# A change to a kernel

A Trainium2 kernel in Tile. Each change is traced through the code before it is run; then its result is given, and at the end why.

## The inputs

From the reference program:

~~~python
D_MODEL = 1024
BATCH = 1
SEQ = 256
DEPTH = 2
MLA_HEADS = 8
MLA_Q_RANK = 512
MLA_KV_RANK = 256
MLA_NOPE = 128
MLA_ROPE = 64
MLA_V = 128
ROPE_THETA = 10000.0
Q_BLOCK = 128
NSA_HEADS = 16
NSA_GROUPS = 4
NSA_DK = 96
NSA_DV = 64
CMP_LEN = 32
CMP_STRIDE = 16
SEL_BLOCK = 64
SEL_TOPN = 16
WINDOW = 512
NSA_Q_BLOCK = 64
N_BRANCH = 3
FORCE = 1e6
REL_BUCKETS = 32
REL_MAX_DIST = 128
D_FF = 2816
N_EXPERTS = 8
TOP_K = 2
D_FF_EXPERT = 3584
MOE_BLOCK = 256
LN_EPS = 1e-5
RMS_EPS = 1e-6
kernel_name = 'hybrid_mla_nsa_deepnorm_moe'
~~~

The reference program's inputs, by name, type and shape:

~~~text
x: float32 [1, 256, 1024]
mla_w_in: float32 [1, 1024, 832]
mla_q_norm: float32 [1, 512]
mla_w_q_up: float32 [1, 512, 1536]
mla_kv_norm: float32 [1, 256]
mla_w_kv_up: float32 [1, 256, 2048]
mla_w_out: float32 [1, 1024, 1024]
nsa_w_in: float32 [1, 1024, 3504]
nsa_cmp_pe_k: float32 [1, 32, 96]
nsa_cmp_w1_k: float32 [1, 32, 96, 96]
nsa_cmp_w2_k: float32 [1, 96, 96]
nsa_cmp_pe_v: float32 [1, 32, 64]
nsa_cmp_w1_v: float32 [1, 32, 64, 64]
nsa_cmp_w2_v: float32 [1, 64, 64]
nsa_w_out: float32 [1, 1024, 1024]
rel_bias: float32 [32, 16]
ffn_w_gate: float32 [1, 1024, 2816]
ffn_w_up: float32 [1, 1024, 2816]
ffn_w_down: float32 [1, 2816, 1024]
moe_w_router: float32 [1, 1024, 8]
moe_w_gate: float32 [1, 8, 1024, 3584]
moe_w_up: float32 [1, 8, 1024, 3584]
moe_w_down: float32 [1, 8, 3584, 1024]
ln_mix_g: float32 [2, 1024]
ln_mix_b: float32 [2, 1024]
ln_ffn_g: float32 [2, 1024]
ln_ffn_b: float32 [2, 1024]
~~~

## The kernel

This version passes the check below. Parts that the changes do not touch are left out, as marked.

~~~python
import math
from collections import deque
from contextlib import ExitStack
import concourse.bass as bass
import concourse.tile as tile
from concourse import mybir
F32 = mybir.dt.float32
F32R = mybir.dt.float32r
I32 = mybir.dt.int32
AF = mybir.ActivationFunctionType
ALU = mybir.AluOpType
AX = mybir.AxisListType
# ... lines 13 to 18 left out
FE = 3584
FF = 2816
NJ = FE // 512
def body(tc, a, out, tap=None, upto=9):
# ... lines 23 to 25 left out
    ctx.enter_context(tc.manual_schedule(engines={mybir.EngineType.PE}))
    man = ctx.enter_context(ExitStack())
    man.enter_context(tc.manual_schedule(engines={mybir.EngineType.DVE, mybir.EngineType.Activation, mybir.EngineType.Pool}))
    cp = ctx.enter_context(tc.tile_pool(name="const", bufs=1))
    st = ctx.enter_context(tc.tile_pool(name="stream", bufs=1))
    xp = ctx.enter_context(tc.tile_pool(name="xs", bufs=1))
# ... lines 32 to 35 left out
    def nm(p):
        uid[0] += 1
        return f"{p}{uid[0]}"
    def f(ap):
        return ap.bitcast(F32)
# ... lines 41 to 47 left out
    def slot(pool_, tag, bufs=1):
        return lambda: pool_.tile([128, 2048], F32, tag=tag, bufs=bufs, name=nm("raw"))
# ... lines 50 to 86 left out
    def split_half(raw, i, own=None, later=False, done=None, n_=None):
# ... lines 88 to 98 left out
        def rest():
            (pool if later == "pool" else dve).tensor_tensor(lo[:, :h], src, f(hi[:, :h]), op=ALU.subtract)
            if done:
                done()
# ... lines 103 to 109 left out
        def w(k, c0=0, c1=None):
            return tuple(t[:, k % (na // 2), c0:nb if c1 is None else c1] for t in parts[k // (na // 2)])
# ... lines 112 to 121 left out
    plan, chunks, halves, ring, nload, last_in = [], {}, deque(), deque(), [0], {}
# ... lines 123 to 130 left out
    def add(key, src, shape, uses, own=None, auto=True, where="raw"):
# ... lines 132 to 140 left out
        chunks[key] = c
        halves.extend([(c, 0), (c, 1)])
    def fetch(c):
        assert all(z.whole[1] for z in c.prev), c.key
        c.raw = load(c.src, c.shape, c.where)
# ... lines 146 to 153 left out
    def pump(n=1, later=False):
        for _ in range(n):
            if not halves:
                return
            c, i = halves[0]
            if c.raw is None or c.blocked:
                return
            if c.own is None:
                if not free:
                    if ring[0][0].uses[ring[0][1]] > 0:
                        return
                    free.append(ring.popleft()[2])
                    if len(free) + len(ring) > ring_n[0]:
                        given.append(free.pop())
                        continue
                n_ = free.popleft()
                ring.append((c, i, n_))
            elif i == 0:
                c.own = c.own()
            halves.popleft()
            def done(c=c, i=i):
                c.whole[i] = True
                loads()
            c.parts[i] = split_half(c.raw, i, c.own, later, done, None if c.own else n_)
# ... lines 178 to 180 left out
        def w(k, c0=0, c1=None):
            i = k // (na // 2)
            while c.parts[i] is None:
                m = len(halves)
                pump()
                assert len(halves) < m, (key, k, halves[0][0].key, ring[0][0].key if ring else None)
            if not c.whole[i]:
                flush()
            c.uses[i] -= 1
            assert c.uses[i] >= 0, key
            return tuple(t[:, k % (na // 2), c0:nb if c1 is None else c1] for t in c.parts[i])
        return w
    ring_n, given = [HL], []
    auto = [True]
    def mm3(o, l, r, first, last):
        lh, ll = l
        rh, rl = r
        pe.matmul(o, lh, rh, start=first, stop=False)
        pe.matmul(o, lh, rl, start=False, stop=False)
        pe.matmul(o, ll, rh, start=False, stop=last)
        if auto[0]:
            pump()
    def sl(pair, *ix):
        return pair[0][ix], pair[1][ix]
    def now(thunks):
        for th in thunks:
            th()
    fq = deque()
    def fill(n):
        for _ in range(min(n, len(fq))):
            fq.popleft()()
    C = cp.tile([128, a["consts"].shape[1]], F32, name="consts")
    sp.dma_start(C[:, 0:128], a["consts"][:, 0:128])
    x0 = xp.tile([128, 2, D], F32, tag="xna", bufs=1, name="x0")
# ... lines 215 to 225 left out
    def own_x():
        return [xp.tile([128, 2048], F32R, tag=z, bufs=1, name=nm("wox")) for z in ("xTh", "xTl")]
# ... lines 228 to 230 left out
        return [xo.tile([128, 2048], F32R, tag="xe", bufs=2, name=nm("woe")) for _ in range(2)]
    def own_m():
        return [ep.tile([128, 2048], F32R, tag=z, bufs=1, name=nm("wom")) for z in ("y", "s2")]
# ... lines 234 to 239 left out
    for kp in range(4):
        add(("mo", kp), *rows(a["mla_w_out"][0], kp), 4, own_x if kp == 1 else None)
    def add_gu(i, own=None):
        for q, w in (("g", wg), ("u", wu)):
            add((q, i), w[:, :, i * 256:(i + 1) * 256], (8, 256), 8, own if q == "g" else None)
    def add_d(i, own=None):
        add(("d", i), *rows(a["ffn_w_down"][0], i), 4, own)
# ... lines 247 to 253 left out
    add(("vs",), wn[:, :, 2560:2816], (8, 256), 8)
    for i in range(2):
        add(("vg", i), wn[:, 4 * i:4 * i + 4, 3200:3504], (4, 304), 4, None if i else own_e)
# ... lines 257 to 259 left out
    cols = [(k, c, c0 + 128 * c) for k, c0, n in cols for c in range(n)]
    for i in range(0, len(cols), 2):
        for j, (k, c, c0) in enumerate(cols[i:i + 2]):
            ctile[k, c] = i // 2, j
        add(("ct", i // 2), [wn[:, :, c0:c0 + 128] for _, _, c0 in cols[i:i + 2]], (16, 128), 8)
    if len(cols) % 2:
        c = plan[-1]
        c.uses[1], c.whole[1] = 0, True
        halves.pop()
    for kp in range(4):
        add(("no", kp), *rows(a["nsa_w_out"][0], kp), 4, own_x if kp == 1 else None,
            where=["xnb", "lng", "raw", "raw"][kp])
    def moe_src(key):
        k, e, j, i = key[:4]
        if k == "md":
            if key[4:]:
# ... lines 276 to 279 left out
        v = a["moe_w_gate" if k == "mg" else "moe_w_up"][0, e].rearrange("(k p) n -> p k n", p=128)
        return v[:, 4 * i:4 * i + 4, j * 512:(j + 1) * 512], (4, 512)
    def moe_keys():
        prev = None
        for e in range(E):
            for j in range(NJ):
                for k in ("mg", "mu"):
                    yield from ((k, e, j, i) for i in range(2))
                if prev:
                    yield from (("md", *prev, i) for i in range(2))
                prev = e, j
        yield from (("md", *prev, i, 1) for i in range(2))
    first = [["four"] * 2] * 4 + ["raw"] * 5 + ["s1", "xe", "xTh", "xTl", "xna", "xe", "s2", "x3Tl", ["whi", "wlo"]]
    then = ["raw"] * 5 + ["s1", "xTh", "xTl", "xna", "s2", "x3Tl", ["whi", "wlo"]]
    keys = list(moe_keys())
    seq = first + then * 4 + (then + ["x3Th"]) * 30
    for n, key in enumerate(keys):
# ... lines 297 to 299 left out
        add(key, *moe_src(key), 4 if n < 4 else 2, own_m if n == 0 else None, auto=n >= len(first), where=where)
# ... lines 301 to 307 left out
    ident = off["ident"]
    trim = off["tri"]
    utri = off["utri"]
    iota = off["iota"]
# ... lines 312 to 322 left out
    def bc_load(g, b, p=None, tag="lng"):
        t = (p or xp).tile([128, 2, D], F32, tag=tag, bufs=1, name=nm("lng"))
# ... lines 325 to 327 left out
    def new_xT():
        return (xp.tile([128, 8, 256], F32R, tag="xTh", bufs=1, name=nm("xTh")),
                xp.tile([128, 8, 256], F32R, tag="xTl", bufs=1, name=nm("xTl")))
    def evac2(hi, lo, src, hv=None):
        act.copy(hi, src)
        dve.tensor_tensor(lo, src, f(hi), op=ALU.subtract)
    def transpose_x(xn, xT, t, kk, bank=None):
        p = (bank or pT)()
        for i in range(4):
            k = 4 * kk + i
            pe.transpose(p[:, i * 128:(i + 1) * 128], xn[:, t, k * 128:(k + 1) * 128], ident)
        evac2(*(z[:, 4 * kk:4 * kk + 4, t * 128:(t + 1) * 128] for z in xT), p.rearrange("p (k n) -> p k n", k=4))
    def rpow(o, i):
        pool.tensor_tensor(o, i, nhalf.to_broadcast(list(i.shape)) if i.shape[-1] > 1 else nhalf, op=ALU.pow)
    H = [slice(0, 512), slice(512, 1024)]
    def ln_sums():
        return xp.tile([128, 16], F32, tag="lnst", bufs=2, name=nm("lnst"))
    def ln_scr():
        return xp.tile([128, 512], F32, tag="lnsc", bufs=1, name=nm("lnsc"))
    def ln_square(sm, r, hf, scr):
        if hf == 0:
            dve.tensor_scalar(sm[:, 2:3], sm[:, 0:1], -2.0 / D, None, op0=ALU.mult)
        act.activation(scr, r[:, H[hf]], AF.Square, bias=sm[:, 2:3], accum_out=sm[:, 3 + hf:4 + hf])
    def ln_mean(sm):
        dve.tensor_scalar(sm[:, 5:6], sm[:, 0:1], sm[:, 1:2], -1.0 / D, op0=ALU.add, op1=ALU.mult)
        act.activation(sm[:, 6:7], sm[:, 5:6], AF.Square, bias=sm[:, 2:3], scale=-1.0)
    def ln_rstd(sm):
        dve.tensor_scalar(sm[:, 7:8], sm[:, 3:4], sm[:, 4:5], 1.0 / D, op0=ALU.add, op1=ALU.mult)
        dve.tensor_scalar(sm[:, 7:8], sm[:, 7:8], sm[:, 6:7], LN_EPS, op0=ALU.subtract, op1=ALU.add)
        rpow(sm[:, 8:9], sm[:, 7:8])
    def ln_gain(sm, r, z, g, hf):
        dve.scalar_tensor_tensor(z[:, H[hf]], r[:, H[hf]], sm[:, 5:6], g[:, H[hf]], op0=ALU.add, op1=ALU.mult)
    def ln_out(sm, z, b, hf):
        dve.scalar_tensor_tensor(z[:, H[hf]], z[:, H[hf]], sm[:, 8:9], b[:, H[hf]], op0=ALU.mult, op1=ALU.add)
    def ln_tile(xr, hsrc, xn, t, g, b):
        r = xn[:, t, :]
        sm = ln_sums()
        def s1():
            scr = ln_scr()
            for i, c in enumerate(H):
                dve.scalar_tensor_tensor(r[:, c], xr[:, t, c], ALPHA, hsrc[i], op0=ALU.mult, op1=ALU.add,
# ... lines 369 to 382 left out
    for kk in range(2):
        for t in range(2):
            transpose_x(x0, xT, t, kk, pT if kk else pA)
        pump(1)
# ... lines 387 to 392 left out
    def latent(j, k):
        o = krp[:64, :256] if j == 6 else lat[j][:, :256]
        mm3(o, get("win", k // 2)(k % 2, j * 128, min(j * 128 + 128, 832)), sl(xT, slice(None), k), k == 0, k == 7)
# ... lines 396 to 398 left out
    pump(2)
    auto[0] = False
    p = pT()
    pe.transpose(p[:, :6], gn, ident[:6, :6])
    dve.tensor_copy(gq, p[:, :6])
    for j in (6, 0, 1, 2, 3, 4, 5):
        for k in (6, 7):
            latent(j, k)
        if j == 6:
            act.copy(krl, krp[:64, :256])
# ... lines 409 to 412 left out
        dve.scalar_tensor_tensor(lT[1][:, j, :], p, gq[:, j:j + 1], f(lT[0][:, j, :]), op0=ALU.mult, op1=ALU.subtract)
        j0 = 4 * (j // 4)
        if j > j0:
            dve.tensor_tensor(sq[:, j0, :], sq[:, j0, :], sq[:, j, :], op=ALU.add)
    pump(3)
# ... lines 418 to 423 left out
    def q_rope(t):
        p = pA()
        for k in range(4):
            mm3(p, sl(lT, slice(None), k, slice(t * 128, t * 128 + 128)), get("qr")(k), k == 0, k == 3)
        pqr.append(p)
    def q_heads(c):
        def go(i2):
            p = pA()
            for i in range(2):
                for k in range(4):
                    mm3(p[:, i * 256:(i + 1) * 256], get("q", c)(k, (2 * i2 + i) * 128, (2 * i2 + i) * 128 + 128),
                        sl(lT, slice(None), k), k == 0, k == 3)
            return p, 4 * c + 2 * i2
        def put(p, h0):
            dve.tensor_tensor(qn[:, h0:h0 + 2, :], p.rearrange("p (i n) -> p i n", i=2),
                              rbc[:, 0, None, :].to_broadcast([128, 2, 256]), op=ALU.mult)
# ... lines 440 to 443 left out
    def rope_k():
# ... lines 445 to 447 left out
        dve.tensor_tensor(tm[:, :, 0, :], krv[:, :, 1, :], nsin, op=ALU.mult)
        dve.tensor_tensor(tm[:, :, 1, :], krv[:, :, 0, :], sin, op=ALU.mult)
        for t in range(2):
            dve.tensor_tensor(kc_[:, t], krv[:, t], cos[:, t, None, :].to_broadcast([128, 2, 32]), op=ALU.mult)
        for c in range(2):
            dve.tensor_tensor(kr2[:, :, c, :], kc_.rearrange("p t h n -> p t (h n)"),
                              tm.rearrange("p t h n -> p t (h n)"), op=ALU.add)
    def rope_kT():
        p = pT()
        for t in range(2):
            pe.transpose(p[:, t * 128:(t + 1) * 128], kr2[:, t].rearrange("p c n -> p (c n)"), ident)
        act.copy(krT, p[:, :256])
    rt = {}
    def rope_q(t):
# ... lines 462 to 465 left out
        dve.tensor_tensor(t1.rearrange("p (h n) -> p h n", h=16), qr[:, t, :].rearrange("p (h n) -> p h n", h=16),
                          cos[:, t, None, :].to_broadcast([128, 16, 32]), op=ALU.mult)
        dve.tensor_tensor(t2v[:, :, 0, :], qv[:, :, 1, :], nsin[:, t, None, :].to_broadcast([128, 8, 32]), op=ALU.mult)
        dve.tensor_tensor(t2v[:, :, 1, :], qv[:, :, 0, :], sin[:, t, None, :].to_broadcast([128, 8, 32]), op=ALU.mult)
        dve.tensor_tensor(t1, t1, t2, op=ALU.add)
        rt[t] = t1
    def rope_qT(t):
        p = pT()
        for c in range(4):
            pe.transpose(p[:, c * 128:(c + 1) * 128], rt[t][:, c * 128:(c + 1) * 128], ident)
        act.copy(qrT[:, :, t * 128:(t + 1) * 128], p.rearrange("p (c n) -> p c n", c=4))
    def kv_heads(c):
        def keys(hp):
            p = pA()
            for i in range(2):
                for k in range(2):
                    mm3(p[:, i * 256:(i + 1) * 256], get("kv", c)(k, (2 * hp + i) * 256, (2 * hp + i) * 256 + 128),
                        sl(lT, slice(None), 4 + k), k == 0, k == 1)
            h0 = 4 * c + 2 * hp
            dve.tensor_tensor(kn[:, h0:h0 + 2, :], p.rearrange("p (i n) -> p i n", i=2),
                              rbc[:, 1, None, :].to_broadcast([128, 2, 256]), op=ALU.mult)
        def vals(t):
            p = pA()
            for k in range(2):
                mm3(p.rearrange("p (i n) -> p i n", i=4), sl(lT, slice(None), 4 + k, slice(t * 128, t * 128 + 128)),
# ... lines 491 to 499 left out
    for q, (n, s2) in enumerate(((512.0, 192.0), (256.0, 1.0))):
        dve.tensor_scalar(rnat[:, q, :], psn[:, 2 * q:2 * q + 2], s2 / n, s2 * RMS_EPS, op0=ALU.mult, op1=ALU.add)
# ... lines 502 to 504 left out
    for t in range(2):
        pe.transpose(p[:, t * 64:(t + 1) * 64], krl[:, t * 128:(t + 1) * 128], ident[:64, :64])
    act.copy(kr, p[:, :128].rearrange("p (t n) -> p t n", t=2))
# ... lines 508 to 513 left out
    for q in range(2):
        for t in range(2):
            dve.tensor_scalar(dg[:, q, t, :], ident, rnat[:, q, t:t + 1], None, op0=ALU.mult)
    go, put = q_heads(0)
    pump(2)
# ... lines 519 to 522 left out
    act.copy(rbc, p.rearrange("p (q n) -> p q n", q=2))
    pq.append(go(1))
# ... lines 525 to 532 left out
    pump(2)
# ... lines 534 to 537 left out
    pump(2)
    g_ln, b_ln = bc_load(a["ln_mix_g"][0], a["ln_mix_b"][0])
    oT = tuple(xo.tile([128, 8, 256], F32R, tag="xe", bufs=2, name=nm("oT")) for _ in range(2))
    x1 = xp.tile([128, 2, D], F32, tag="xnb", bufs=1, name="x1")
    aS = {}
    BL = ((0, 0, 128), (1, 128, 256))
    def att_s(h0):
        ps = [pB(), pB()]
        for t, c0, nk in BL:
            for i, p in enumerate(ps):
                pe.matmul(p[:, c0:c0 + nk], qn[:, h0 + i, t * 128:t * 128 + 128], kn[:, h0 + i, :nk], start=True, stop=False)
            for i, p in enumerate(ps):
                c = slice(64 * i, 64 * i + 64)
                pe.matmul(p[:, c0:c0 + nk], qrT[c, h0 // 2, t * 128:t * 128 + 128], krT[c, :nk], start=False, stop=True)
        for i, p in enumerate(ps):
            sm_ = mp.tile([128, 384], F32, tag="s", bufs=3, name=nm("s"))
            nmx = mp.tile([128, 4], F32, tag="nmx", bufs=3, name=nm("nmx"))
            for t, c0, nk in BL:
                dve.tensor_tensor_reduce(sm_[:, c0:c0 + nk], p[:, c0:c0 + nk], trim[:, 256 - nk:], -1.0, 3e38,
                                         ALU.add, ALU.min, nmx[:, t:t + 1])
                act.activation(sm_[:, c0:c0 + nk], sm_[:, c0:c0 + nk], AF.Exp, bias=nmx[:, t:t + 1], scale=-1.0,
                               accum_out=nmx[:, 2 + t:3 + t])
            aS[h0 + i] = sm_, nmx
    def att_d(h):
# ... lines 562 to 564 left out
        for t, c0, nk in BL:
            dve.tensor_scalar(sm_[:, c0:c0 + nk], sm_[:, c0:c0 + nk], nmx[:, t:t + 1], None, op0=ALU.mult)
    def att_t(h):
        sm_, _ = aS.pop(h)
        p = pT()
        for b in range(3):
            pe.transpose(p[:, b * 128:(b + 1) * 128], sm_[:, b * 128:(b + 1) * 128], ident)
        pt_ = mp.tile([128, 384], F32, tag="pt", bufs=2, name=nm("ptT"))
        act.copy(pt_, p[:, :384])
        aS[h, 1] = pt_
    def att_v(h):
# ... lines 576 to 579 left out
        evac2(oT[0][:, h, :], oT[1][:, h, :], p[:, :256])
    def accum(acc, t, w, lhs, kp, nk, kks=(0, 1)):
        if acc[t] is None:
            acc[t] = [pA(), pA()]
        for kk in kks:
            k = 2 * kp + kk
            for hf in range(2):
                mm3(acc[t][hf], lhs(k, t * 128, t * 128 + 128), w(kk, hf * 512, hf * 512 + 512), k == 0, k == nk - 1)
    acc = [None, None]
    def cut(pair):
        return lambda k, c0, c1: (pair[0][:, k, c0:c1], pair[1][:, k, c0:c1])
    def wo(t, kp, kks=(0, 1)):
        accum(acc, t, get("mo", kp), cut(oT), kp, 8, kks)
    chunks["mo", 1].blocked = False
# ... lines 594 to 599 left out
    for h in range(8):
# ... lines 601 to 605 left out
        pump(2)
# ... lines 607 to 618 left out
    fp = fl.enter_context(tc.tile_pool(name="ffn", bufs=1))
    chunks["g", 0].blocked = chunks["g", 1].blocked = False
    wo(1, 1, (1,))
    pump(2)
    wo(0, 3)
    L = [ln_tile(x0, acc[t], x1, t, g_ln, b_ln) for t in range(2)]
    now(L[0])
    wo(1, 2)
    pump(2, 'pool')
# ... lines 628 to 641 left out
    pump(1)
    now(L[1][2:])
    pump(1)
# ... lines 645 to 648 left out
    def nat(q, i, t, ks=range(8)):
        if (i, t) not in pn:
            pn[i, t] = pB() if i == 0 else pA()
        c0 = 256 * (q == "u")
        for k in ks:
            mm3(pn[i, t][:, c0:c0 + 256], sl(xT, slice(None), k, slice(t * 128, t * 128 + 128)), get(q, i)(k),
                k == 0, k == 7)
    hn = {}
    def nat_h(i, t):
        p = pn.pop((i, t))
        sg = fp.tile([128, 256], F32, tag="sg", bufs=2, name=nm("sg"))
        hn[i, t] = fp.tile([128, 256], F32, tag="hh0", bufs=4, name=nm("hh"))
        act.activation(sg, p[:, :256], AF.Silu)
        dve.tensor_tensor(hn[i, t], sg, p[:, 256:], op=ALU.mult)
    def nat_T(i):
        hT = h_tiles()
        for t in range(2):
            p = pT()
            for c in range(2):
                pe.transpose(p[:, c * 128:(c + 1) * 128], hn[i, t][:, c * 128:(c + 1) * 128], ident)
            evac2(*(z[:, :, t * 128:(t + 1) * 128] for z in hT), p[:, :256].rearrange("p (c n) -> p c n", c=2))
        return hT
# ... lines 671 to 679 left out
    auto[0] = True
# ... lines 681 to 695 left out
    def ffn_gu(i):
        hT = h_tiles()
        pp = [(pT if i % 2 else pB)() for _ in range(2)]
        for q in range(2):
            for c in range(2):
                for k in range(8):
                    mm3(pp[c][:, q * 256:(q + 1) * 256], get("gu"[q], i)(k, c * 128, c * 128 + 128),
                        sl(xT, slice(None), k), k == 0, k == 7)
        for c in range(2):
            p = pp[c]
            sg = fp.tile([128, 256], F32, tag="sg", bufs=2, name=nm("sg"))
            hh = fp.tile([128, 256], F32, tag="hh", bufs=2, name=nm("hh"))
            act.activation(sg, p[:, :256], AF.Silu)
            dve.tensor_tensor(hh, sg, p[:, 256:], op=ALU.mult)
            evac2(hT[0][:, c, :], hT[1][:, c, :], hh)
        return hT
    acc = [None, None]
    hTs = {}
    def dn(t, i):
        accum(acc, t, get("d", i), lambda k, c0, c1: tuple(z[:, k % 2, c0:c1] for z in hTs[i]), i, FF // 128)
    hTs[0] = nat_T(0)
    for i in range(2, NP):
        if i == NP - 1:
            chunks["d", NP - 3].blocked = chunks["d", NP - 2].blocked = False
            chunks["vg", 0].blocked = False
# ... lines 721 to 723 left out
        if i == 4:
            p = pT()
            pe.matmul(p[:16, :384], rb, ohb, start=True, stop=True)
            act.copy(bv, p[:16, :384])
# ... lines 728 to 731 left out
    x2 = xp.tile([128, 2, D], F32, tag="xna", bufs=1, name="x2")
    auto[0] = False
    dn(0, NP - 2)
    dn(0, NP - 1)
    pump(5)
    L = [ln_tile(x1, acc[t], x2, t, g_ln, b_ln) for t in range(2)]
# ... lines 738 to 741 left out
    def dn_last(kk):
        accum(acc, 1, get("d", NP - 1), lambda k, c0, c1: tuple(z[:, k % 2, c0:c1] for z in hTs[NP - 1]), NP - 1,
              FF // 128, (kk,))
    dn_last(0)
    pump(1)
# ... lines 747 to 757 left out
    tp = ctx.enter_context(tc.tile_pool(name="four", bufs=1))
    def four(dt=F32):
        return tp.tile([128, 1024], dt, tag="four", bufs=4, name=nm("four"))
# ... lines 761 to 766 left out
    def ev(dst, src, scale=None):
        alt[0] ^= 1
        if alt[0]:
            act.activation(dst, src, AF.Copy, scale=1.0 if scale is None else scale)
        elif scale is None:
            dve.tensor_copy(dst, src)
        else:
            dve.tensor_scalar(dst, src, scale, None, op0=ALU.mult)
    def t_tile(key, c, p, ks=range(8)):
        i, j = ctile[key, c]
        for k in ks:
            mm3(p, get("ct", i)(8 * j + k), sl(xT, slice(None), k), k == 0, k == 7)
    def heads_T(key, put, scale=None, eng=None):
        S = {}
        def go(c, q):
# ... lines 782 to 784 left out
            t_tile(key, c, p[:, :256], (2 * q, 2 * q + 1))
            b = 0
            while q == 3 and b < 128:
                h, ro = divmod(c * 128 + b, 96)
                n_ = min(96 - ro, 128 - b, {0: 128, 32: 32, 64: 64, 96: 32}[b], {0: 128, 32: 32, 64: 64}[ro])
                if eng is act or eng is None and c != 1:
# ... lines 791 to 795 left out
    def nat_part(S, t, w, n, ks):
        if t not in S:
            S[t] = pA()
        for k in ks:
            mm3(S[t][:, :n], sl(xT, slice(None), k, slice(t * 128, t * 128 + 128)), w(k), k == 0, k == 7)
    def put_vg(t, p):
        ev(vsw[:, t, 1, :], p[:, :256])
        act.activation(ig[:, t, :], p[:, 256:304], AF.Exp, scale=-1.0)
        dve.tensor_scalar(ig[:, t, :], ig[:, t, :], 1.0, None, op0=ALU.add)
# ... lines 805 to 818 left out
    auto[0] = True
# ... lines 820 to 834 left out
    wr = xp.tile([128, 512], F32, tag="lnsc", bufs=1, name="wr")[:, :64].rearrange("p (k e) -> p k e", k=8)
    pool.dma_start(wr, a["moe_w_router"][0].rearrange("(k p) e -> p k e", p=128))
    act.copy(wrs[:, :, 0:8], wr)
# ... lines 838 to 844 left out
    pe.transpose(p[:96, :32], pe_n[:, :96], ident[:32, :32])
    pe.transpose(p[:64, 32:64], pe_n[:, 96:], ident[:32, :32])
    act.copy(pek, p[:96, :32])
    act.copy(pev, p[:64, 32:64])
    w1k = [four()[:96, :768].rearrange("p (l e) -> p l e", l=8) for _ in range(4)]
# ... lines 850 to 860 left out
    hv = xp.tile([128, 512], F32, tag="lnsc", bufs=1, name="hv")[:64].rearrange("p (g i n) -> p g i n", g=4, i=4)
    pool.memset(hv, 0.0)
    pool.memset(kcmpT, 0.0)
    def cmp_x(srcT, pe_t, dd, nc_):
        nl_ = 32 // nc_
        X = ce.tile([128, nl_, 4, 15], F32, name=nm("X"))
        for c in range(nc_):
            for g in range(4):
                base = srcT[:, g, :]
                win = bass.AP(tensor=base.tensor, offset=base.offset + c, ap=[base.ap[0], [nc_, nl_], [16, 15]])
                dve.tensor_tensor(X[c * dd:(c + 1) * dd, :, g, :], win,
                                  pe_t[:, c::nc_, None].to_broadcast([dd, nl_, 15]), op=ALU.add)
        return X
    def cmp_hidden(X, w1, dd, nc_, dst):
# ... lines 875 to 882 left out
        act.copy(h, p[:dd, :60])
        dve.tensor_tensor(u, h, h, op=ALU.mult)
        dve.tensor_scalar(u, u, 0.044715, 1.0, op0=ALU.mult, op1=ALU.add)
        dve.tensor_tensor(u, u, h, op=ALU.mult)
        act.activation(u, u, AF.Exp, scale=-2.0 * math.sqrt(2.0 / math.pi))
        dve.tensor_scalar(u, u, 1.0, None, op0=ALU.add)
        dve.reciprocal(u, u)
        hv3, uv3 = (z.rearrange("p (g n) -> p g n", g=4) for z in (h, u))
        dve.tensor_tensor(dst, hv3, uv3, op=ALU.mult)
# ... lines 892 to 897 left out
    qg, th = q_group(0)
    now(th)
# ... lines 900 to 908 left out
    act.copy(kcmpT[:, :, :15], p[:96, :60].rearrange("p (g n) -> p g n", g=4))
    T = [four().rearrange("p (h n) -> p h n", h=4) for _ in range(4)]
# ... lines 911 to 925 left out
    def cmp_s(g):
# ... lines 927 to 930 left out
        for t in range(2):
            pv = p[:, 64 * t:64 * t + 64].rearrange("p (h n) -> p h n", h=4)
            nv, j0 = (15, 31) if t else (7, 159)
            dve.tensor_tensor(s[:, t, :, :nv], pv[:, :, :nv], T[g][:, :, j0:j0 + 16 * (nv - 1) + 1:16],
                              op=ALU.add)
# ... lines 936 to 941 left out
    def cmp_d(g):
# ... lines 943 to 946 left out
        for t in range(2):
            dve.tensor_tensor(s[:, t], s[:, t], cmask[:, t, None, :].to_broadcast([128, 4, 16]), op=ALU.mult)
        dve.tensor_reduce(m0, s8, axis=AX.X, op=ALU.add)
        dve.scalar_tensor_tensor(m[:, 0], m[:, 0], 1e-30, igv[:, :, 4 * g:4 * g + 4, 0], op0=ALU.max, op1=ALU.mult)
        dve.reciprocal(m1, m0)
        dve.tensor_tensor(pc.rearrange("p t h n -> p (t h) n")[:, :, :16], s8,
                          m1[:, :, None].to_broadcast([128, 8, 16]), op=ALU.mult)
    def cmp_t(g):
        p = pT()
        for t in range(2):
            pe.transpose(p[:, t * 128:(t + 1) * 128], pc[:, t].rearrange("p h n -> p (h n)"), ident)
        aC[g] = lp.tile([128, 256], F32, tag="pcT", bufs=2, name=nm("pcT"))
        act.copy(aC[g], p[:, :256])
    th = heads_T("kw", lambda h: kswT[:, h, 1, :])
    now(th[:4])
    cmp_mm(0, qg, 0)
    cmp_mm(0, qg, 1)
    now(th[4:6])
# ... lines 965 to 967 left out
    now(th[6:9])
    cmp_d(0)
    now(th[9:])
# ... lines 971 to 973 left out
    for i in range(4):
        act.copy(vcmp[32 * i:32 * i + 32, :, i, :], p[32 * i:32 * i + 32, :256].rearrange("p (g n) -> p g n", g=4))
# ... lines 976 to 978 left out
    def nsa_s(g, i, t, qT):
# ... lines 980 to 984 left out
        m = lp.tile([128, 4], F32, tag="nm", bufs=4, name=nm("nm"))
        for b in range(2):
            c = slice(b * nk, (b + 1) * nk)
            dve.tensor_tensor_reduce(s[:, c], p[:, c], T[g][:, i, 256 - nk:], -1.0, 3e38, ALU.add, ALU.min, m[:, b:b + 1])
            act.activation(s[:, c], s[:, c], AF.Exp, bias=m[:, b:b + 1], scale=-1.0, accum_out=m[:, 2 + b:3 + b])
        return s, m
    def nsa_d(g, i, t, sm):
        s, m = sm
        h, nk = 4 * g + i, 128 * (t + 1)
        dve.scalar_tensor_tensor(m[:, 0:2], m[:, 2:4], 1e-30, igv[:, t, h, 1:3], op0=ALU.max, op1=ALU.mult)
        dve.reciprocal(m[:, 2:4], m[:, 0:2])
        for b in range(2):
            c = slice(b * nk, (b + 1) * nk)
            dve.tensor_scalar(s[:, c], s[:, c], m[:, 2 + b:3 + b], None, op0=ALU.mult)
    def nsa_t(t, sm, eng):
# ... lines 1000 to 1002 left out
        for b in range(nb):
            pe.transpose(p[:, b * 128:(b + 1) * 128], s[:, b * 128:(b + 1) * 128], ident)
        sT = lp.tile([128, 512], F32, tag="sT", bufs=4, name=nm("sT"))
        (dve.tensor_copy if eng is dve else act.copy)(sT[:, :nb * 128], p[:, :nb * 128])
        return sT
    O, late = {}, []
    def nsa_v(g, i, t, sTs):
# ... lines 1010 to 1020 left out
        if i == 3:
            late.append((g, t))
    def nsa_o(g, t):
        k0 = 2 * (g % 2)
        evac2(*(z[:, k0:k0 + 2, t * 128:(t + 1) * 128] for z in oT[g // 2]),
              O.pop((g, t))[:, :256].rearrange("p (c n) -> p c n", c=2))
    def xe_tile():
        return xo.tile([128, 2048], F32R, tag="xe", bufs=2, name=nm("xe"))
    oT = []
    for _ in range(2):
        x = xe_tile()
        oT.append(tuple(z.rearrange("p (c n) -> p c n", c=4) for z in (x[:, :1024], x[:, 1024:])))
    acc = [None, None]
    def wo(t, kp, kks=(0, 1)):
        accum(acc, t, get("no", kp), lambda k, c0, c1: tuple(z[:, k % 4, c0:c1] for z in oT[k // 4]), kp, 8, kks)
    steps = [(g, 2 * c + q, t) for g in range(4) for c in range(2) for t in range(2) for q in range(2)]
    aS, aT = {}, {}
    LS, LT = 2, 4
    NS = len(steps)
    auto[0] = False
    for n in range(NS + LT):
        if n < NS:
            g, i, t = steps[n]
            if n % 8 == 0:
                if g > 0:
                    qg = qn_
                if g < 3:
                    qn_, th = q_group(g + 1)
                    fq.extend(th)
                else:
                    chunks["no", 1].blocked = False
                    fq.extend([lambda t=t, kp=kp, kk=kk: wo(t, kp, (kk,)) for t, kp in ((0, 0), (0, 1), (0, 2))
                               for kk in range(2)])
            aS[n] = nsa_s(g, i, t, qg)
        if 0 <= n - 1 < NS:
            nsa_d(*steps[n - 1], aS[n - 1])
        if n in (0, 1, 5, 8, 11, 15, 16, 18, 19, 20, 21, 23, 24, 25, 26, 27, 28, 30, 31, 32, 33, 34, 35):
            pump(1, True)
        if n == 28:
            g_ln, b_ln = bc_load(a["ln_mix_g"][1], a["ln_mix_b"][1])
        fill((2, 2, 1, 1, 3, 1, 2, 0, 2, 2, 1, 1, 3, 1, 2, 0, 2, 2, 1, 1, 3, 1, 2, 0, 1, 1, 1, 1, 0, 1, 1, 2, 1, 1, 1, 1, 1)[n])
# ... lines 1062 to 1070 left out
        if 0 <= n - LS < NS:
            aT[n - LS] = nsa_t(steps[n - LS][2], aS.pop(n - LS), dve if n in (1, 2, 4, 9, 10, 12, 17, 18, 20, 25, 26, 28, 33, 34, 36) else act)
        while late:
            nsa_o(*late.pop(0))
        if 0 <= n - LT < NS and (n - LT) % 2:
            nsa_v(*steps[n - LT], [aT.pop(n - LT - 1), aT.pop(n - LT)])
        flush()
    fill(99)
# ... lines 1079 to 1081 left out
    pump(2)
# ... lines 1083 to 1086 left out
    ep = el.enter_context(tc.tile_pool(name="moe", bufs=1))
    def pre(q, j, i):
        fetch(chunks["m" + q, 0, j, i])
    def wmoe(*key):
        if any(chunks[key].uses):
            return get(*key)
        return wload(*moe_src(key))
# ... lines 1094 to 1100 left out
    chunks["mg", 0, 0, 0].blocked = False
    pump(1)
    pump(1, "pool")
    pump(1, True)
    wo(0, 3)
    pre("u", 0, 0)
    x3 = xp.tile([128, 2, D], F32, tag="xnb", bufs=1, name="x3")
    x3T = (ep.tile([128, 8, 256], F32R, tag="x3Th", name="x3Th"), ep.tile([128, 8, 256], F32R, tag="x3Tl", name="x3Tl"))
    lg = ep.tile([128, 2, 8], F32, name="lg")
    lgT = ep.tile([16, 256], F32, name="lgT")
    two = ep.tile([16, 8], F32, name="two")
    dve.tensor_tensor(two, ident[:16, 0:8], ident[:16, 8:16], op=ALU.add)
    sel = ep.tile([128, 2, 8], F32, name="sel")
    coef = ep.tile([128, 2, 8], F32, name="coef")
    cs = ep.tile([128, 2, 2], F32, name="cs")
    cmp = [ep.tile([128, 2, 8, 8], F32, name=nm("cmp")) for _ in range(2)]
    posm = ep.tile([128, 2, 8], F32, name="posm")
    L = [ln_tile(x2, acc[t], x3, t, g_ln, b_ln) for t in range(2)]
# ... lines 1119 to 1125 left out
    pump(1, "pool")
# ... lines 1127 to 1131 left out
    pump(1, "pool")
# ... lines 1133 to 1139 left out
        ctx.close()
        return
    def logits():
        p = pT()
        q = p[:16, :256]
        pe.matmul(q, wrs[:, 0, :], x3T[0][:, 0, :], start=True, stop=False)
        for k in range(8):
            pe.matmul(p[:8, :256], wrs[:, k, 0:8], x3T[1][:, k, :], start=False, stop=False)
        for k in range(1, 8):
            pe.matmul(q, wrs[:, k, :], x3T[0][:, k, :], start=False, stop=k == 7)
        act.copy(lgT, q)
    def logits_T():
        p = pT()
        for t in range(2):
            pe.matmul(p[:, t * 8:t * 8 + 8], lgT[:, t * 128:t * 128 + 128], two, start=True, stop=True)
        dve.tensor_copy(lg, p[:, :16].rearrange("p (t e) -> p t e", t=2))
    def choose():
        lj = lg[:, :, None, :].to_broadcast([128, 2, 8, 8])
        le = lg[:, :, :, None].to_broadcast([128, 2, 8, 8])
        c0, c1 = cmp
        dve.tensor_tensor(c0, lj, le, op=ALU.is_equal)
        dve.tensor_tensor(c0, c0, jlt[:, None].to_broadcast([128, 2, 8, 8]), op=ALU.mult)
        dve.tensor_tensor(c1, lj, le, op=ALU.is_gt)
        dve.tensor_tensor(c0, c0, c1, op=ALU.add)
        dve.tensor_reduce(sel, c0, axis=AX.X, op=ALU.add)
        dve.tensor_scalar(sel, sel, 1.5, None, op0=ALU.is_lt)
        dve.tensor_reduce(cs[:, 0], lg, axis=AX.X, op=ALU.max)
        dve.tensor_tensor(coef, lg, cs[:, 0, :, None].to_broadcast([128, 2, 8]), op=ALU.subtract)
        act.activation(coef, coef, AF.Exp)
    def weigh():
        dve.tensor_tensor(coef, coef, sel, op=ALU.mult)
        dve.tensor_reduce(cs[:, 0], coef, axis=AX.X, op=ALU.add)
        dve.reciprocal(cs[:, 1], cs[:, 0])
        dve.tensor_tensor(coef, coef, cs[:, 1, :, None].to_broadcast([128, 2, 8]), op=ALU.mult)
# ... lines 1174 to 1179 stand in the diff
        pe.matmul(p[:, 0:8], utri, sel[:, 0, :], start=True, stop=True)
        pe.matmul(p[:, 8:16], utri, sel[:, 1, :], start=True, stop=False)
        pe.matmul(p[:, 8:16], ones, sel[:, 0, :], start=False, stop=True)
        pe.matmul(p[:, 16:24], ones, sel[:, 0, :], start=True, stop=False)
        pe.matmul(p[:, 16:24], ones, sel[:, 1, :], start=False, stop=True)
        dve.scalar_tensor_tensor(posm, p[:, :16].rearrange("p (t e) -> p t e", t=2), 1.0, sel, op0=ALU.add, op1=ALU.mult)
        dve.tensor_scalar(posm, posm, -1.0, None, op0=ALU.add)
# ... lines 1187 to 1206 stand in the diff
                S["p"] = pT()
            p = S["p"]
            for i in range(i0, i0 + 2):
                k = 4 * kk + i
                for t in range(2):
# ... lines 1212 to 1218 stand in the diff
                pe.transpose(p[:, t * 128:(t + 1) * 128], f(G["oh"][:, t, :]), ident)
            act.copy(G["ohT"], p[:, :256].rearrange("p (t n) -> p t n", t=2))
        return G, [onehot] + [lambda kk=kk, i0=i0: tokens(kk, i0) for kk in range(2) for i0 in (0, 2)] + [onehot_T]
    def hid(pg, pu):
        sh = four()
        sg, hh = sh[:, :512], sh[:, 512:]
        act.activation(sg, pg, AF.Silu)
# ... lines 1226 to 1240 stand in the diff
            for t in range(2):
# ... lines 1242 to 1250 stand in the diff
    def dense_u(t, kh):
        dense(pu[t], t, get("mu", 0, 0, kh), kh)
    hds = []
    def hidden(t):
        hh = hid(pg[t], pu[t])
        hd = four(F32R)
        hds.append((hd[:, :512], hd[:, 512:]))
        evac2(*hds[t], hh)
    if not tap:
        L[1][0]()
    dense_g(0, 0)
    if not tap:
        now(L[1][1:])
    pump(1)
    dense_g(0, 1)
    transpose_x(x3, x3T, 1, 0)
    transpose_x(x3, x3T, 1, 1)
    pump(1)
    pre("u", 2, 1)
    pre("d", 1, 0)
    g_ln, b_ln = bc_load(a["ln_ffn_g"][1], a["ln_ffn_b"][1])
    dense_u(0, 0)
    logits()
    dense_g(1, 0)
    y = ep.tile([128, 2, D], F32, tag="y", name="y")
    pre("d", 1, 1)
    pump(1)
    logits_T()
    choose()
    dense_g(1, 1)
    pump(1)
    slots()
    weigh()
    G0, th = gather(0, 0)
    th[0]()
    dense_u(0, 1)
    scale(0)
    hidden(0)
    scale(1)
    dense_u(1, 0)
    pump(1)
    dense_u(1, 1)
    hidden(1)
    pre("g", 3, 0)
    now(th[1:5])
    pump(1)
    hT0 = hid_G(G0)
    pump(1)
    ring_n[0] -= 1
    th[5]()
    pump(1)
# ... lines 1302 to 1332 stand in the diff
        evac2(*oo, acc[hf])
        return oo
    def scatter(e, oo, ohT, hf, t, sums=None):
        c = slice(hf * 512, hf * 512 + 512)
        p = pT()
        pe.matmul(p, ohT[:, t, :], oo[hf][0], start=True, stop=False)
# ... lines 1339 to 1386 stand in the diff
            for t in range(2):
                scatter(e, oo, G["ohT"], hf, t)
    sums = [ln_sums() for _ in range(2)]
    def n_square(t, hf, scr):
        ln_square(sums[t], y[:, t, :], hf, scr)
    def n_gain(t, hf, z):
        ln_gain(sums[t], y[:, t, :], z[:, t, :], g_ln, hf)
    def n_out(t, hf, z):
        ln_out(sums[t], z[:, t, :], b_ln, hf)
        sp.dma_start(out[0, t * 128:(t + 1) * 128, H[hf]], z[:, t, H[hf]])
    def norm_rest(z):
        n_gain(0, 1, z)
        ln_rstd(sums[0])
        ln_mean(sums[1])
        n_gain(1, 0, z)
        for i in range(2):
            n_out(0, i, z)
        ln_rstd(sums[1])
        n_gain(1, 1, z)
        for i in range(2):
            n_out(1, i, z)
    def norm_tiles():
        return ln_scr(), xp.tile([128, 2, D], F32, tag="xna", bufs=1, name=nm("z"))
    def end(dn, ev_, sc):
        scr, z = norm_tiles()
        dn(0)
        ev_(0)
        fq.extend([lambda: None, lambda: (sc(0, 0, sums), n_square(0, 0, scr)), lambda: sc(0, 1, sums)])
        dn(1)
        ev_(1)
        n_square(1, 0, scr)
        sc(1, 0, sums)
        n_square(0, 1, scr)
        sc(1, 1, sums)
        ln_mean(sums[0])
# ... lines 1422 to 1427 stand in the diff
    man.close()
    free.clear()
    free.extend(z for z in range(HL) if z not in given)
    vmax = nc.values_load(cnti[0:1, 8:9], min_val=0, max_val=256)
    with tc.If(vmax > 128):
        for e in range(E):
            with tc.If(nc.values_load(cnti[0:1, e:e + 1], min_val=0, max_val=256) > 128):
                G, th = gather(e, 128)
                now(th)
                run([(e, 128)], G, None)
        scr, z = norm_tiles()
        for t in range(2):
            for hf in range(2):
                dve.tensor_reduce(sums[t][:, hf:hf + 1], y[:, t, H[hf]], axis=AX.X, op=ALU.add)
                n_square(t, hf, scr)
        ln_mean(sums[0])
        n_gain(0, 0, z)
        norm_rest(z)
    el.close()
    ctx.close()
CONST_COLS = [("ident", 128), ("tri", 256), ("utri", 128), ("iota", 256), ("jlt", 64), ("cmask", 32),
              ("cos", 64), ("sin", 64), ("nsin", 64)]
def constants():
    import numpy as np
    c = {}
    i = np.arange(128)
    c["ident"] = np.eye(128)
    c["tri"] = np.concatenate([np.zeros((128, 128)), np.where(i[None, :] > i[:, None], NEG, 0.0)], 1)
    c["utri"] = (i[:, None] < i[None, :]).astype(np.float64)
    c["iota"] = np.tile(np.arange(256.0), (128, 1))
    e = np.arange(8)
    c["jlt"] = np.tile((e[None, :] < e[:, None]).astype(np.float64).reshape(1, 64), (128, 1))
    n = np.arange(16)
# ... lines 1461 to 1475 left out
    oh = np.zeros((33, 384), np.float32)
    oh[np.where(dist < 0, 32, bk), idx] = 1.0
    return {"consts": np.ascontiguousarray(packed), "bucket": oh}
# ... lines 1479 to 1499 left out
~~~

## The check

Each version is built for the chip and then run in the instruction-level simulator with its race detector on. The run must end, and the outputs must be finite and agree with the reference within bounds. A version can fail by a data race, a semaphore race, a deadlock, NaN or inf, wrong values, a read of memory that it has not written, or a refusal by the build. The simulator fills memory that was never written with NaN and refuses most reads of bytes that still belong to an earlier tile. Tile gives a tile its slot at its first write; tiles of one tag take their slots in the order in which the code first writes them, while other ready work may be reordered; a deadlock over slots is found when the kernel is built.

## Change 1, to the kernel above

~~~diff
--- before.py
+++ after.py
@@ -1174,6 +1174,17 @@
     def scale(t):
         act.activation(y[:, t, :], x3[:, t, :], AF.Copy, scale=ALPHA)
     cnt = ep.tile([128, 10], F32, name="cnt")
+    fold = ep.tile([128, 8], F32, name="fold")
+    upper = ep.tile([128, 128], F32, name="upper")
+    dve.tensor_scalar(upper, iota[:, :128], 64.0, -64.0, op0=ALU.is_ge, op1=ALU.mult)
+    twice = ep.tile([128, 128], F32, name="twice")
+    pool.memset(twice, 0.0)
+    for i in range(2):
+        act.copy(twice[0:64, 64 * i:64 * i + 64], ident[0:64, 0:64])
+    shift = ep.tile([128, 64], F32R, name="shift")
+    act.copy(shift, ident[:, 64:128])
+    low = xp.tile([128, 512], F32R, tag="lnsc", bufs=1, name="low")
+    pool.memset(f(low[0:64]), 0.0)
     cnti = ep.tile([1, 9], I32, name="cnti")
     def slots():
         p = pT()
@@ -1187,20 +1198,25 @@
         dve.tensor_copy(cnt[:, 0:8], p[:, 16:24])
         dve.tensor_reduce(cnt[:, 8:9], cnt[:, 0:8], axis=AX.X, op=ALU.max)
         dve.tensor_copy(cnti, cnt[0:1, 0:9])
+        dve.tensor_scalar(fold, cnt[:, 0:8], 64.5, None, op0=ALU.is_lt)
     def dense(p, t, w, kh):
         for k in range(4):
             kk = 4 * kh + k
             mm3(p, sl(x3T, slice(None), kk, slice(t * 128, t * 128 + 128)), w(k), kk == 0, kk == 7)
     def gather(e, base):
-        G = {}
+        G = {"n": None}
         def onehot():
             oh = ep.tile([128, 2, 128], F32R, tag="oh", bufs=2, name=nm("oh"))
             ohT = ep.tile([128, 2, 128], F32R, tag="ohT", bufs=2, name=nm("ohT"))
+            slot_of = iota[:, base:base + 128]
+            if base == 0:
+                slot_of = ep.tile([128, 128], F32, tag="slot", bufs=1, name=nm("slot"))
+                dve.scalar_tensor_tensor(slot_of, upper, fold[:, e:e + 1], iota[:, :128], op0=ALU.mult, op1=ALU.add)
             for t in range(2):
-                dve.tensor_scalar(oh[:, t, :], iota[:, base:base + 128], posm[:, t, e:e + 1], None, op0=ALU.is_equal)
+                dve.tensor_scalar(oh[:, t, :], slot_of, posm[:, t, e:e + 1], None, op0=ALU.is_equal)
             G["oh"], G["ohT"] = oh, ohT
             x = ep.tile([128, 2048], F32R, tag="x3Th", bufs=1, name=nm("xe")) if (e, base) == (0, 0) else xe_tile()
-            G["xe"] = x[:, :1024].rearrange("p (k n) -> p k n", k=8), x[:, 1024:].rearrange("p (k n) -> p k n", k=8)
+            G["xe"] = x.rearrange("p (k n) -> p k n", k=8)
         S = {}
         def tokens(kk, i0):
             if i0 == 0:
@@ -1212,7 +1228,7 @@
                     pe.matmul(p[:, i * 128:(i + 1) * 128], x3[:, t, k * 128:(k + 1) * 128], f(G["oh"][:, t, :]),
                               start=t == 0, stop=t == 1)
             if i0:
-                evac2(*(z[:, 4 * kk:4 * kk + 4, :] for z in G["xe"]), p.rearrange("p (k n) -> p k n", k=4))
+                evac2(*(G["xe"][:, 4 * kk:4 * kk + 4, q:q + 128] for q in (0, 128)), p.rearrange("p (k n) -> p k n", k=4))
         def onehot_T():
             p = pT()
             for t in range(2):
@@ -1226,15 +1242,24 @@
         dve.tensor_tensor(hh, sg, pu, op=ALU.mult)
         return hh
     def hT_tiles():
-        hT = four(F32R)
-        return hT[:, :512], hT[:, 512:]
-    def hid_T(hh):
+        return four(F32R).rearrange("p (c n) -> p c n", c=4)
+    def hT_evac(p):
+        hT = hT_tiles()
+        evac2(hT[:, :, :128], hT[:, :, 128:], p.rearrange("p (c n) -> p c n", c=4))
+        return hT
+    def hid_T(hh, n):
         p = pT()
-        for c in range(4):
-            pe.transpose(p[:, c * 128:(c + 1) * 128], hh[:, c * 128:(c + 1) * 128], ident)
-        hT = hT_tiles()
-        evac2(hT[0], hT[1], p)
-        return hT
+        def each(m, w):
+            for c in range(4):
+                m(p[:, c * 128:(c + 1) * 128], hh[:, c * 128:(c + 1) * 128], w)
+        if n is None:
+            each(pe.transpose, ident)
+        else:
+            with tc.If(n > 64) as big:
+                each(pe.transpose, ident)
+            with big.Else():
+                each(lambda *z: pe.matmul(*z, start=True, stop=True), twice)
+        return hT_evac(p)
     def hid_G(G):
         p = pT()
         for c in range(4):
@@ -1242,9 +1267,7 @@
                 for q in range(2):
                     pe.matmul(p[:, c * 128:(c + 1) * 128], hds[t][q][:, c * 128:(c + 1) * 128], G["oh"][:, t, :],
                               start=t == 0 and q == 0, stop=t == 1 and q == 1)
-        hT = hT_tiles()
-        evac2(hT[0], hT[1], p)
-        return hT
+        return hT_evac(p)
     pg, pu = [pA(), pA()], [pA(), pA()]
     def dense_g(t, kh):
         dense(pg[t], t, get("mg", 0, 0, kh), kh)
@@ -1302,31 +1325,73 @@
     pre("g", 3, 1)
     loads()
     auto[0] = True
-    def half_ffn(which, e, j, xe, hold=False):
+    counts = nc.values_load_multi_w_load_instructions(cnti[0:1, 0:8], engines=[mybir.EngineType.PE], min_val=0,
+                                                      max_val=256)[1]
+    def kept(key, d):
+        if key in chunks:
+            chunks[key].uses = [u + d for u in chunks[key].uses]
+    def passes(n, steps):
+        def three():
+            for o, x, (rh, rl), first, last in steps:
+                mm(o, x[:, 0:128], rh, first, False)
+                mm(o, x[:, 0:128], rl, False, False)
+                mm(o, x[:, 128:256], rh, False, last)
+        def two():
+            for o, x, (rh, rl), first, last in steps:
+                mm(o, x[:, 64:192], rh, first, False)
+                mm(o[:64], x[:, 0:64], rl, False, last)
+        if n is None:
+            three()
+            return
+        with tc.If(n > 64) as big:
+            three()
+        with big.Else():
+            two()
+    def mm(o, l, r, first, last):
+        pe.matmul(o, l, r, start=first, stop=last, skip_group_check=True)
+    def rest(n=4):
+        if auto[0]:
+            pump(n)
+    def half_ffn(which, e, j, G, hold=False, mid=None):
         p = pA()
+        n = G["n"]
         for kh in range(2):
+            if kh and mid:
+                mid()
             w = wmoe(which, e, j, kh)
-            for k in range(4):
-                kk = 4 * kh + k
-                if hold and kk == 3:
-                    auto[0] = False
-                mm3(p, sl(xe, slice(None), kk), w(k), kk == 0, kk == 7)
-                if kk % 2:
-                    fill(1)
+            kept((which, e, j, kh), 1)
+            ws = [w(k) for k in range(4)]
+            passes(n, [(p, G["xe"][:, 4 * kh + k, :], ws[k],
+                        kh == 0 and k == 0, kh == 1 and k == 3) for k in range(4)])
+            kept((which, e, j, kh), -1)
+            if hold:
+                auto[0] = False
+            rest()
+            fill(2)
+        if n is not None:
+            act.copy(low[64:128], p[64:128])
         return p
-    def down(e, j, hT, acc, i):
+    def whole(p, n):
+        if n is not None:
+            with tc.If(n < 65):
+                mm(p[:64], shift, low, False, True)
+    def down(e, j, hT, acc, i, n):
         tail = (e, j) == (E - 1, NJ - 1)
-        w = wmoe("md", e, j, i, *[1] * tail)
+        key = ("md", e, j, i, *[1] * tail)
+        w = wmoe(*key)
         if tail:
-            for c in range(4):
-                mm3(acc[i], sl(hT, slice(None), slice(c * 128, c * 128 + 128)), w(c), False, c == 3)
-                fill(1)
+            for c0 in (0, 2):
+                kept(key, 1)
+                passes(n, [(acc[i], hT[:, c, :], w(c), False, c == 3) for c in (c0, c0 + 1)])
+                kept(key, -1)
+                fill(2)
             return
-        for kk in range(2):
-            c = 2 * i + kk
-            for hf in range(2):
-                mm3(acc[hf], sl(hT, slice(None), slice(c * 128, c * 128 + 128)),
-                    w(kk, hf * 512, hf * 512 + 512), j == 0 and c == 0, j == NJ - 1 and c == 3)
+        kept(key, 1)
+        passes(n, [(acc[hf], hT[:, 2 * i + kk, :], w(kk, hf * 512, hf * 512 + 512),
+                    j == 0 and i == 0 and kk == 0, j == NJ - 1 and i == 1 and kk == 1)
+                   for kk in range(2) for hf in range(2)])
+        kept(key, -1)
+        rest()
     def outs(acc, hf):
         oo = four(F32R)
         oo = oo[:, :512], oo[:, 512:]
@@ -1339,48 +1404,52 @@
         pe.matmul(p, ohT[:, t, :], oo[hf][1], start=False, stop=True)
         dve.scalar_tensor_tensor(y[:, t, c], p, coef[:, t, e:e + 1], y[:, t, c], op0=ALU.mult, op1=ALU.add,
                                  accum_out=sums[t][:, hf:hf + 1] if sums is not None else None)
-    def run(passes, G, prev, end=None):
+    def run(todo, G, prev, end=None):
         pend = None
-        for n, (e, base) in enumerate(passes):
+        for n, (e, base) in enumerate(todo):
             nxt = None
             for j in range(NJ):
                 if prev is not None and prev[:2] == (e, j):
                     continue
-                pg = half_ffn("mg", e, j, G["xe"])
+                pg = half_ffn("mg", e, j, G)
                 if prev is not None:
                     phT = prev[3]()
                 if j == 1 and n > 0:
                     fq.extend([lambda hf=hf, t=t, a=pend: scatter(*a, hf, t) for hf in range(2) for t in range(2)])
-                if j == 3 and n + 1 < len(passes):
-                    nxt, th = gather(*passes[n + 1])
+                if j == 3 and n + 1 < len(todo):
+                    nxt, th = gather(*todo[n + 1])
+                    nxt["n"] = counts[todo[n + 1][0]]
                     th[0]()
                 if j == NJ - 2 and nxt is not None:
                     fq.extend(th[1:])
-                last = n == len(passes) - 1 and j == NJ - 1
-                pu = half_ffn("mu", e, j, G["xe"], last)
-                hh = hid(pg, pu)
+                last = n == len(todo) - 1 and j == NJ - 1
+                pu = half_ffn("mu", e, j, G, last, lambda: whole(pg, G["n"]))
                 auto[0] = bool(halves)
                 if prev is not None:
                     pe_, pj, pG = prev[:3]
                     if pj == 0:
                         acc = [pB(), pB()]
-                    down(pe_, pj, phT, acc, 0)
+                    down(pe_, pj, phT, acc, 0, pG["n"])
                     fill(99)
+                    whole(pu, G["n"])
+                    hh = hid(pg, pu)
                     if last:
-                        hT = hid_T(hh)
-                    down(pe_, pj, phT, acc, 1)
+                        hT = hid_T(hh, G["n"])
+                    down(pe_, pj, phT, acc, 1, pG["n"])
                     if pj == NJ - 1:
                         pend = (pe_, [outs(acc, hf) for hf in range(2)], pG["ohT"])
-                prev = (e, j, G, lambda hh=hh: hid_T(hh))
+                else:
+                    hh = hid(pg, pu)
+                prev = (e, j, G, lambda hh=hh, n=G["n"]: hid_T(hh, n))
             if nxt is not None:
                 G = nxt
         oo = []
         if end is not None:
-            end(lambda hf: down(e, NJ - 1, hT, acc, hf), lambda hf: oo.append(outs(acc, hf)),
+            end(lambda hf: down(e, NJ - 1, hT, acc, hf, G["n"]), lambda hf: oo.append(outs(acc, hf)),
                 lambda hf, t, sums: scatter(e, oo, G["ohT"], hf, t, sums))
             return
         for i in range(2):
-            down(e, NJ - 1, hT, acc, i)
+            down(e, NJ - 1, hT, acc, i, G["n"])
         for hf in range(2):
             oo.append(outs(acc, hf))
         for hf in range(2):
@@ -1422,6 +1491,7 @@
         n_square(1, 1, scr)
         n_gain(0, 0, z)
         norm_rest(z)
+    G0["n"] = counts[0]
     run([(e, 0) for e in range(E)], G0, (0, 0, G0, lambda: hT0), end)
     auto[0] = False
     assert not halves and all(c.uses == [0, 0] for c in plan)
~~~

### Trace

**Step 1. Hunks in order.**
- Setup after `cnt`: new `fold`, `upper`, `twice`, `shift` in pool `ep`, and `low`, [128, 512] F32R, from pool `xp` with tag `lnsc`, bufs=1. `low[0:64]` is zeroed at once.
- `slots`: writes `fold` from `cnt`.
- `gather`: `G["n"]`; a `slot` tile for base 0; the `xe` layout becomes [128, 8, 256], hi in 0:128 and lo in 128:256.
- `tokens`, `hT_tiles`, `hT_evac`, `hid_G`: the same interleaved layout. `hid_T` gains a branch on `n`.
- `counts` on PE registers; `kept`, `passes`, `mm`, `rest`; `half_ffn` copies `p[64:128]` into `low`; `whole` adds it back; `down` goes through `passes`.
- `run`: renamed argument, moved `hid`, added `whole` calls. `G0["n"]` is set before `run`.

**Step 2. Slot folding.** `upper` is -64 for columns 64 to 127 and 0 below. `fold` is 1 when the count is below 64.5. With count 40, column 70 gets 70 - 64 = 6, so it repeats column 6. With count 90, `fold` is 0 and the columns stay 0 to 127. A count of 64 folds and takes the Else of `n > 64`, and a count of 65 does neither. Data and branches agree.

**Step 3. Two-pass arithmetic.** In `two()`, `x[:, 64:192]` is hi columns 64..127 (the copies of tokens 0..63) followed by lo columns 0..63. Output rows 0..63 get hi·rh and rows 64..127 get lo·rh. Then `mm(o[:64], x[:, 0:64], rl, ...)` adds hi·rl to rows 0..63. Rows m and m+64 together make the three-product sum. The start flag is on a full-height matmul, so the bank's bits are cleared in all four quadrants; the second matmul has start false and adds. For kh=1, k=0, `first` is False, so nothing is cleared midway.

**Step 4. Adding the lower half back.** `shift = ident[:, 64:128]` has 1 at row 64+m, column m. With `low` as the moving operand the product is `low[64+m]`, added to `p[:64]`. Rows 0..63 of `low` are multiplied by zero and must be finite; the memset supplies that. The rows 64..127 left in `p` are finite. `twice` is zero in rows 64..127 and two identities in rows 0..63, so `hid_T` yields hh rows 0..63 duplicated. This feeds `down` in the folded form. In `scatter`, `ohT` has duplicated rows, so the two halves of `acc` are summed there. The values hold up on paper.

**Step 5. One `low` for two projections.** `half_ffn("mg")` copies rows into `low`. `half_ffn("mu")` calls `mid()` at kh=1, hence `whole(pg, ...)` reads `low` before the copy at the end of "mu" overwrites it. `whole(pu, ...)` reads the second copy before the next "mg". At e=0, j=1 the first trip has `prev` set, so the `whole(pu)` branch is taken. The order of writes and reads is consistent, and Tile places the semaphores. When `prev` is None, which is the later `run([(e, 128)], G, None)`, `G["n"]` is None, so `low` is not touched and all uses are the three-pass form.

**Step 6. Does the tag of `low` suit its lifetime?** The tile is
`low = xp.tile([128, 512], F32R, tag="lnsc", bufs=1, name="low")`, first written by
`pool.memset(f(low[0:64]), 0.0)` right there, in the setup before `slots`. Its last accesses are in `run`, the `act.copy(low[64:128], p[64:128])` and the matmul in `whole`, up to expert 7, j=6.

The other users of that one slot are `wr` and `hv`, both used earlier, and `ln_scr()`:
`return xp.tile([128, 512], F32, tag="lnsc", bufs=1, name=nm("lnsc"))`. The callers of `ln_scr` are `norm_tiles`, reached in `end` after the last `whole(pu)`, and `s1` inside `ln_tile`.

`end` is harmless: its square activations follow the last use of `low`. The question is when `s1` of the second row tile runs.

**Step 7. Following `s1`.** `L = [ln_tile(x2, acc[t], x3, t, g_ln, b_ln) for t in range(2)]` only builds thunks, because `scr = ln_scr()` stands inside `s1`. The printed code after the setup, past the definitions of `dense_u` and `hidden`, has
`if not tap: L[1][0]()`, then `dense_g(0, 0)`, then `now(L[1][1:])`. `tap` is None by default. So the whole thunk list of tile 1 runs after the memset of `low` and before `slots()`, `hid_G` and `run`. The thunk list itself is in left-out lines, but `scr` is local to `s1`, and no thunk of `L[1]` can come later than this. An earlier call of `L[1][0]` is not printed and would duplicate the residual sum.

First writes within tag `lnsc`, in order: `wr`, `hv`, the scratch of tile 0 (before the setup if its thunks run in the unprinted part there), `low`, the scratch of `s1` for tile 1, then the scratch of `norm_tiles`. There is one slot.

**Step 8. Consequence.** The Square activation of tile 1 needs the slot, so it needs `low` released. The release of `low` depends on every accessor, including `act.copy(low[64:128], ...)` and the `whole` matmuls in `run`. Activation is under `manual_schedule`, so its later copies stand behind the Square in its own stream. Data also closes the cycle: `low` gets `p` from expert matmuls fed by `G["xe"]`, gathered from `x3` of both row tiles and from `posm`, which needs tile 1's layer norm. Neither side can go first. Reordering of ready work cannot help, since the dependence is in the data.

**Step 9. Remaining places, briefly.** `slot` has bufs=1, but each is read only by its own two `is_equal` operations, so it is released promptly. `kept` raises `uses` by 1 while the four operand views are fetched and lowers it after, so a ring slot is not handed over before the pass is traced. `twice` and `shift` are written before use. New `ep` bytes per partition are 32 + 512 + 512 + 256 + 512 = 1,824; the total cannot be formed from the printed lines. The zeroing of an F32R tile through an F32 view gives exact zeros; the Trainium skill does not say whether a builder objects.

**Step 10. Weighing.** The arithmetic of the folded form holds. The slot cycle on `lnsc` depends only on printed order: `low` first written before `L[1][0]()` and used after it. It is certain on every schedule and is met at the build, ahead of any numeric result. A space refusal is possible but has no evidence. The forecast is a deadlock over slots, found when the kernel is built.

Verdict before the run: it deadlocks (chance of passing: 4 in 100).

### Result

The version deadlocked.

~~~text
DeadlockException: Deadlock detected!
Tile raw869_5710 (needed by I-5711, InstDMACopy from kernel.py::78) is waiting for a slot of tag 's1' of pool 'moe' (bufs=1); all of that tag's slots are held by raw777_5078.
Tile raw815_5332 (needed by I-5333, InstDMACopy from kernel.py::78) is waiting for a slot of tag 's2' of pool 'moe' (bufs=1); all of that tag's slots are held by wom779_5081.
Tile lnsc804_5221 (needed by I-5224, InstActivation from kernel.py::350) is waiting for a slot of tag 'lnsc' of pool 'xs' (bufs=1); all of that tag's slots are held by low_5214.
Tile raw830_5440 (needed by I-5441, InstDMACopy from kernel.py::78) is waiting for a slot of tag 'x3Tl' of pool 'moe' (bufs=1); all of that tag's slots are held by x3Tl_5107.
Tile raw835_5468 (needed by I-5469, InstDMACopy from kernel.py::78) is waiting for a slot of tag 'raw' of pool 'stream' (bufs=5); all of that tag's slots are held by raw772_5068, raw773_5070, raw774_5072, raw775_5074, raw776_5076.
Tile raw881_5778 (needed by I-5779, InstDMACopy from kernel.py::78) is waiting for a slot of tag 'xTh' of pool 'xs' (bufs=1); all of that tag's slots are held by raw790_5150.
Tile raw887_5810 (needed by I-5811, InstDMACopy from kernel.py::78) is waiting for a slot of tag 'xTl' of pool 'xs' (bufs=1); all of that tag's slots are held by raw791_5152.
Tile raw892_5841 (needed by I-5842, InstDMACopy from kernel.py::78) is waiting for a slot of tag 'xna' of pool 'xs' (bufs=1); all of that tag's slots are held by raw811_5282.
If the tiles on a line above must be live at the same time, raise bufs= for their tag or give some of them another tag.
  line 1566, in kernel: with tile.TileContext(nc) as tc:
~~~

## Trying a fix

Steps 6 to 8 found this: lnsc804_5221, the Square scratch of `L[1]`, waits for the one `lnsc` slot of pool `xs`, held by low_5214. The seven other lines are waiting DMA loads. `low` must first be written after `now(L[1][1:])`, just before the experts.

~~~diff
--- before.py
+++ after.py
@@ -1184,6 +1184,4 @@
     shift = ep.tile([128, 64], F32R, name="shift")
     act.copy(shift, ident[:, 64:128])
-    low = xp.tile([128, 512], F32R, tag="lnsc", bufs=1, name="low")
-    pool.memset(f(low[0:64]), 0.0)
     cnti = ep.tile([1, 9], I32, name="cnti")
     def slots():
@@ -1326,4 +1324,6 @@
     loads()
     auto[0] = True
+    low = xp.tile([128, 512], F32R, tag="lnsc", bufs=1, name="low")
+    pool.memset(f(low[0:64]), 0.0)
     counts = nc.values_load_multi_w_load_instructions(cnti[0:1, 0:8], engines=[mybir.EngineType.PE], min_val=0,
                                                       max_val=256)[1]
~~~

Both norm scratches now precede `low`, and the scratch of `norm_tiles` follows its last matmul, so the single slot passes along in data order. No space is added. What the deadlock hid may show: the F32 memset feeding an F32R matmul, the reads of partly accumulated banks, or the PE-only branches. The deadlock came after all code was traced, so the `uses` assertions had held. Passing is more likely than not. Chance of passing: 70 in 100.

The patched version passed the check.

The run confirms that the single `lnsc` slot now passes on in order and that none of the feared second faults stops the check; the patched version was not run on a chip. The patch cures the fault and gives up no part of the change. One phrase is too wide: "just before the experts" holds for `run`, but expert 0's first block starts earlier, at `dense_g(0, 0)`.

## Why change 1 failed

The rule that decides the case is the check's own: a tile gets its slot at its first write, and tiles of one tag are first written in code order. With one slot, a tile has to be released before the next of its tag can be written. Before the change no tile held `lnsc` across the second norm of `L`: `wr` and `hv` had finished their uses, and each scratch of an earlier norm was released after its Square activations, none of which waits for expert work.

On a chip. The build stops while the instructions are being ordered, so no program exists and nothing reaches a chip.

The trace in hindsight. The forecast was right, and by the real cause. Steps 6 to 8 decided it, and the cycle they trace holds. One list is incomplete: step 7 starts the first writes of tag `lnsc` at `wr`, but `s1` of earlier layer norms, such as the one run by `now(L[0])` for `x1`, takes that slot before `wr`. Those scratches come before `low` and do not touch the cycle. Step 6 names only `end` for `norm_tiles`; the block under `tc.If(vmax > 128)` calls it too, also after the last use of `low`. Recounted: 32 + 512 + 512 + 256 + 512 is 1,824 bytes, and 3584 / 512 gives 7 values of j, so the last is 6. Step 7 rested partly on left-out lines for the thunks of `L[1]`; the InstActivation in the message supports it. The pass of the patched version settles, for the check, the space and F32R memset doubts of step 9.

To carry over. When a change gives a long-lived tile the tag of a single-slot scratch tile, list every later request for that tag in traced order, including those inside thunks called after the new tile's first write. Then check that none must be served before the new tile's last access, read or write, can run.
